# A change to a kernel

A Trainium2 kernel in raw Bass. Each change is traced through the code before it is run; then its result is given, and at the end why.

## The inputs

From the reference program:

~~~python
D_MODEL = 1024
BATCH = 1
SEQ = 256
DEPTH = 1
D_MIX = D_MODEL
D_A = D_MIX // 2
D_B = D_MIX - D_A
HEAD_CH = 64
N_HEADS_A = D_A // HEAD_CH
N_HEADS_B = D_B // HEAD_CH
CONV_A_WIDTH = 3
CONV_B_WIDTH = 31
D_IN = 3 * D_A + 2 * D_B
N_GROUPS = 4
EXPERTS_PER_GROUP = 8
N_EXPERTS = N_GROUPS * EXPERTS_PER_GROUP
TOP_K_IN_GROUP = 2
D_EXPERT = D_MODEL // 2
EPS = 1e-6
DEPTH_2 = 2
CHUNK = 64
HEAD_DIM = 64
H_A = 8
LEFT_CHUNKS = 8
REL_MAX = 256
H_B = 4
H_C = 8
H_IDX = 4
D_IDX = 64
TOPK_MAX = 256
H_X = 4
MEM_LEN = 256
D_FF = -(-8 * D_MODEL // (3 * 256)) * 256
QB = 128
ROPE_THETA = 10000.0
W_A = H_A * HEAD_DIM
W_B = H_B * 2 * HEAD_DIM
W_C = H_C * HEAD_DIM
IN_SPLITS = (W_A, W_A, W_A, W_B, W_B, W_B, W_C, W_C, W_C, H_IDX * D_IDX, D_IDX, H_IDX, 3 * D_MODEL)
N_IN = 3 * W_A + 3 * W_B + 3 * W_C + H_IDX * D_IDX + D_IDX + H_IDX + 3 * D_MODEL
REL_TABLE = CHUNK + REL_MAX
_drawn_inputs = setup_inputs
def setup_inputs(seed=0):
    out = dict(first_inputs(seed))
    for name, value in second_inputs(seed + 1).items():
        if name != "x":
            out[name + "_2"] = value
    return out
def setup_inputs(seed=0):
    import zlib
    import numpy as np
    out = dict(_drawn_inputs(seed))
    spreads = {}
    factors = {'b_route_group': 8.0, 'b_route_expert': 3.048, 'norm_cross_2': 6.014, 'mem_norm_2': 4.153}
    for name, (base, spread) in spreads.items():
        noise = np.random.default_rng([zlib.crc32(name.encode()), seed]).standard_normal(out[name].shape)
        drawn = base * np.exp(spread * noise) if base else spread * noise
        out[name] = __import__('jax').numpy.asarray(drawn.astype(out[name].dtype))
    for name, factor in factors.items():
        out[name] = (out[name] * factor).astype(out[name].dtype)
    return out
~~~

## The kernel

This version passes the check below. Parts that the changes do not touch are left out, as marked.

~~~python
from contextlib import ExitStack
import numpy as np
import concourse.bass as bass
from concourse import mybir
F32 = mybir.dt.float32
F32R = mybir.dt.float32r
I32 = mybir.dt.int32
ALU = mybir.AluOpType
ACT = mybir.ActivationFunctionType
AX = mybir.AxisListType
P = 128
SEQ = 256
D = 1024
KD = D // P
TT = SEQ // P
HALF = 512
D_A = 512
CH = 64
TAPS_A, TAPS_B = 3, 31
PAD_A, PAD_B = 1, 15
EPS = 1e-6
N_GROUPS, PER_GROUP = 4, 8
N_EXPERTS = N_GROUPS * PER_GROUP
PAIRS = N_EXPERTS // 2
D_EXPERT = 512
SLOTS = 64
MAX_PASSES = SEQ // SLOTS
LAYERS = 2
CHUNK = 64
REL = 320
REL_ROW = CHUNK + REL
TOPK = min(256, SEQ // 4)
D_FF = 2816
KF = D_FF // P
SCALE = float(CH) ** -0.5
NEG = -1.0e30
LAYER_LINKS = 124
TAKEN = -3.0e38
RING = 6
RAW = 3
PARTS = 4
PIECE = 4096
DUOS = 4
DUO = 1024
CONST = {}
# ... lines 46 to 51 left out
N_CONST = _at
# ... lines 53 to 68 left out
MIX_PIECES = [("w_in", c) for c in (3, 4, 0, 2, 1)] + [("w_out", 0), ("w_out", 1)]
Q_A, K_A, V_A, Q_B, K_B, V_B, Q_C, K_C, V_C = (("in", 512 * i, 512) for i in range(9))
IDX = ("in", 4608, 324)
GATES = [("in", 4932 + 512 * i, 512) for i in range(6)]
DOWN = [(0, 3), (3, 6), (6, 9), (9, 12), (12, 15), (15, 18), (18, 22)]
LAYER_PIECES = ([Q_A, K_A, V_A, Q_B, K_B, V_B, IDX] + GATES[:2] + [Q_C, K_C, V_C] + GATES[2:]
                + [("up", b) for b in range(3)] + [("out", 0), ("out", 1), ("q_x",), ("kv_x",), ("o_x",)]
                + [("gu", i) for i in range(KF // 2)] + [("down", i) for i in range(len(DOWN))])
N_MIX, N_LAYER = len(MIX_PIECES), len(LAYER_PIECES)
assert N_LAYER % RAW == 0
def is_split(piece):
    return piece[0] == "gu" or (piece[0] == "in" and piece[2] == HALF)
SPLIT_THROUGH = [4 * sum(is_split(p) for p in LAYER_PIECES[:i + 1]) for i in range(N_LAYER)]
DIRECT_THROUGH = [sum(not is_split(p) for p in LAYER_PIECES[:i + 1]) for i in range(N_LAYER)]
N_CHUNKS, N_DIRECT = SPLIT_THROUGH[-1], DIRECT_THROUGH[-1]
LOADS = [2 if p[0] == "gu" else 1 for p in LAYER_PIECES]
EARLY = (["mem0", "mem1", "x0", "x1", "n_mem", "n_mix"] + [f"win{i}" for i in range(5)]
         + ["ln_mean", "ln_var", "heads0", "heads1", "wout0", "wout1", "n_ffn", "tok0", "tok1", "logits", "rank"])
LATE = ["n_final"]
LAST = ["n_last", "out0", "out1"]
UNITS = ([("A", c, t) for c in range(4) for t in range(TT)] + [("B", c, t) for c in range(4) for t in range(TT)]
         + [("C", c, t) for c in range(4) for t in range(TT)] + [("X", c, t) for c in range(2) for t in range(TT)])
N_UNITS = len(UNITS)
ROPES = ["qb", "kb", "idx", "qc", "kc"]
def attention(first, last, extra):
    steps = []
    for s in range(first, last + 2):
        if s < last:
            steps.append(("scores", s))
        steps += extra.get(s, [])
        if first <= s - 1 < last:
            steps.append(("turn", s - 1))
        if first <= s - 2 < last:
            steps.append(("apply", s - 2))
    return steps
def gate_parts(starts, piece, gate):
    return {s + o: [("gates", piece + i, gate + i, o)] for i, s in enumerate(starts) for o in range(4)}
WORK = ([("norm", "mix"), ("lam",), ("proj", 0, "qa"), ("proj", 1, "ka"), ("proj_v", 2, "va"),
# ... lines 107 to 109 left out
        + attention(0, 8, gate_parts((1, 5), 7, 0))
        + [("index", 0), ("index", 1), ("proj", 9, "qc"), ("proj", 10, "kc"), ("rope", 3, "qc"),
           ("proj_v", 11, "vc"), ("rope", 4, "kc")]
        + attention(8, 24, gate_parts((9, 13, 17, 21), 12, 2))
        + [("subln",)] + [("up", 16 + b, b) for b in range(3)]
        + [("out", 19, 0), ("out", 20, 1), ("norm", "cross"), ("cross_q", 21), ("cross_kv", 22)]
        + attention(24, 28, {}) + [("cross_o", 23), ("norm", "ffn")]
        + [("gate_up", 24 + i, i) for i in range(KF // 2)] + [("down",)])
def with_splits(work):
    out, split, used = [], 0, 0
    piece_of = [i for i, p in enumerate(LAYER_PIECES) if is_split(p) for _ in range(4)]
    direct_left = [i for i, p in enumerate(LAYER_PIECES) if not is_split(p)]
    for w in work:
        used += {"proj": 4, "proj_v": 4, "gate_up": 4, "gates": 1}.get(w[0], 0)
        if w[0] == "turn":
            out.append(w)
        while (w[0] not in ("gates", "scores", "apply") and split < N_CHUNKS and split < used + PARTS - 1
               and not (direct_left and direct_left[0] <= piece_of[split] - RAW)):
            out.append(("split", split))
            split += 1
        assert split >= used
        if w[0] != "turn":
            out.append(w)
        if direct_left and w[0] in ("index_proj", "up", "out", "cross_q", "cross_kv", "cross_o"):
            assert direct_left.pop(0) == w[1]
    assert split == used == N_CHUNKS
    return out
WORK_SPLIT = with_splits(WORK)
POOL_CHUNKS = range(SPLIT_THROUGH[8], SPLIT_THROUGH[11])
def low_parts(n, on_pool):
    return sum((j in POOL_CHUNKS) == on_pool for j in range(n + 1))
def tenants(work):
    names = []
    for w in work:
        kind = w[0]
        if kind == "norm":
            names.append(f"l_{w[1]}")
        elif kind in ("proj", "proj_v"):
# ... lines 148 to 163 left out
            names.append(f"out_{w[2]}")
        elif kind == "cross_q":
            names.append("xq")
        elif kind == "cross_kv":
            names.append("xkv")
        elif kind == "cross_o":
            names += ["xo_0", "xo_1"]
        elif kind == "gate_up":
            names.append(f"gu_{w[2]}")
        elif kind == "down":
            names += ["dn_0", "dn_1"]
    return names
def seat(names, before, at):
    units = others = 0
    for name in names:
        assert name not in at, name
        if name.startswith("u_"):
            d, units = units % 3, units + 1
        elif name.startswith("g_"):
            d = 3
        else:
            d, others = others % DUOS, others + 1
        at[name] = (d, before[d])
        before[d] += 1
def build(nc, x, mem, cst, vec1, vec2, relpad, w_in, w_out, w1, w3, w2, w_in_2, w_up_a, w_up_b, w_up_c,
# ... lines 189 to 197 left out
    with ExitStack() as ctx:
        def sb(name, shape, dt=F32):
            return ctx.enter_context(nc.sbuf_tensor(name, shape, dt))
        def sem(name):
            return ctx.enter_context(nc.semaphore(name))
        psum = ctx.enter_context(nc.psum_tensor("psum", [P, DUOS, DUO], F32))
        with ExitStack() as first_block:
            ring = first_block.enter_context(nc.sbuf_tensor("ring", [P, RING, PIECE], F32))
        raw = sb("raw", [P, RAW, PIECE])
        w_hi = sb("w_hi", [P, PARTS, KD * P], F32R)
        w_lo = sb("w_lo", [P, PARTS, KD * P], F32R)
# ... lines 209 to 217 left out
        eps = sb("eps", [P, 1])
        v1 = sb("v1", [P, N_VEC1])
        v2 = sb("v2", [P, N_VEC2])
        big = sb("big", [P, 24 * SEQ])
        qk = sb("qk", [P, 16 * SEQ])
        vals = sb("vals", [P, 2, TT, HALF])
        outs = sb("outs", [P, 3, 4, SEQ])
        win = sb("win", [P, 8, SEQ])
        probs = sb("probs", [P, 3, 2, SEQ])
# ... lines 227 to 235 left out
        def c(name):
            a, b = CONST[name]
            return consts[:, a:b]
        def g1(name):
            a, b = VEC1[name]
            return v1[:, a:b]
        def g2(name):
            a, b = VEC2[name]
            return v2[:, a:b]
        ident = c("ident")
        def view(t, at, *dims):
            n = int(np.prod(dims))
            ap = t[:, at:at + n]
            if len(dims) == 2:
                return ap.rearrange("p (a b) -> p a b", a=dims[0])
            if len(dims) == 3:
                return ap.rearrange("p (a b c) -> p a b c", a=dims[0], b=dims[1])
            return ap
# ... lines 254 to 269 left out
        hidT = view(big, 3840 + 1280, 4, P)
        ysb = view(qk, 0, D)
        gates = view(big, 0, 24, SEQ)
        act = view(big, 0, KF, SEQ)
        heads = {n: view(qk, 4 * SEQ * i, 4, SEQ) for i, n in enumerate(("qa", "ka", "qb", "kb"))}
        heads["qc"], heads["kc"] = heads["qa"], heads["ka"]
        heads["idx"] = qiT
# ... lines 277 to 284 left out
        used = [0]
        def small(*dims):
            n = int(np.prod(dims))
            at = used[0]
            used[0] += n
            assert used[0] <= 1024
            return view(route, at, *dims) if len(dims) > 1 else route[:, at:at + n]
        G, E = N_GROUPS, PER_GROUP
# ... lines 293 to 312 left out
        (consts_in, mem_in, x_in, vec2_in, turned, sq_ready, sums_done, std_ready, h_ready, x_ready,
# ... lines 314 to 316 left out
         w2_done, ysb_ready, scat_done, scat_added, moe_chain,
         lam_dot, lam_exp, rot_done, cos_ready, rope_ready, idx_raw, idx_done, relu_ready, selneg_ready,
         scores_done, rowmax_ready, exp_ready, probs_ready, probsT_done, probsT_ready, attn_done, subln_ready,
         direct_done, chunk_used, w_hi_ready, w_lo_ready, w_lo_pool_ready, h_half, h_hi_ready, h_lo_ready, gates_ready, held, conv_ready, shifted, kx_ready, mixed_ready, silu_ready, layer_chain, last_chain, otok_ready, out_done) = (sem(n) for n in (
            "consts_in mem_in x_in vec2_in turned sq_ready sums_done std_ready h_ready x_ready "
            "dve_chain act_chain pad_ready conv_a_ready gate_b_ready ub_ready yb_raw centred silu_b y_ready "
            "logits_done gexp_ready gneg_ready d12_ready e12_ready member_ready ranks_done passes_ready "
            "credit_moe sel_ready gathered xs_ready w1_done w3_done silu1_ready hid_ready hidT_done hidT_ready "
            "w2_done ysb_ready scat_done scat_added moe_chain "
            "lam_dot lam_exp rot_done cos_ready rope_ready idx_raw idx_done relu_ready selneg_ready "
            "scores_done rowmax_ready exp_ready probs_ready probsT_done probsT_ready attn_done subln_ready "
            "direct_done chunk_used w_hi_ready w_lo_ready w_lo_pool_ready h_half h_hi_ready h_lo_ready gates_ready held conv_ready shifted kx_ready mixed_ready silu_ready layer_chain last_chain otok_ready out_done").split())
        def duo(name):
            return psum[:, seats[name][0], :]
        def enter(eng, name, l=0):
            d, n = seats[name]
            eng.wait_ge(duo_free[d], l * layer_tenancies[d] + n + 1)
        def freed(eng, name, l=0):
            d, n = seats[name]
            eng.wait_ge(duo_free[d], l * layer_tenancies[d] + n + 2)
        def free_of(name):
            return duo_free[seats[name][0]]
        def slot_of(i):
            return ring[:, i % RING, :]
        def done_piece(eng, i):
            eng.wait_ge(piece_done, i + 1)
        def arrived(eng, i):
            eng.wait_ge(ring_full[i % RING], (i // RING + 1) * 16)
        def raw_of(i):
            return raw[:, i % RAW, :]
        def raw_arrived(eng, i, l):
            so_far = sum(LOADS[j] for j in range(i % RAW, i + 1, RAW))
            a_layer = sum(LOADS[j] for j in range(i % RAW, N_LAYER, RAW))
            eng.wait_ge(raw_full[i % RAW], (l * a_layer + so_far) * 16)
        def product_done(eng, i, l):
            if is_split(LAYER_PIECES[i]):
                eng.wait_ge(chunk_used, l * N_CHUNKS + SPLIT_THROUGH[i] + PARTS)
            else:
                eng.wait_ge(direct_done, l * N_DIRECT + DIRECT_THROUGH[i] + RAW)
        def parts_ready(eng, n, l):
            if n in POOL_CHUNKS:
                eng.wait_ge(w_lo_pool_ready, l * len(POOL_CHUNKS) + low_parts(n, True))
            else:
                eng.wait_ge(w_lo_ready, l * (N_CHUNKS - len(POOL_CHUNKS)) + low_parts(n, False))
        def low_part(eng, n, l):
            eng.wait_ge(w_hi_ready, l * N_CHUNKS + n + 1)
            if eng is nc.gpsimd:
                eng.sem_inc(held, 1)
            return eng.tensor_tensor(chunk_part(w_lo, n), chunk_raw(n), chunk_part(w_hi, n).bitcast(F32), ALU.subtract)
        def raw_free(eng, i, l):
            before, back = (i - RAW, 0) if i >= RAW else (i - RAW + N_LAYER, 1)
            if is_split(LAYER_PIECES[before]):
                assert not back
                parts_ready(eng, SPLIT_THROUGH[before] - 1, l)
            else:
                eng.wait_ge(direct_done, l * N_DIRECT + DIRECT_THROUGH[before] + RAW - back * N_DIRECT)
        def chunk_source(n):
            i = next(j for j in range(N_LAYER) if SPLIT_THROUGH[j] > n)
            return i, n - (SPLIT_THROUGH[i] - 4)
        def chunk_raw(n):
            i, o = chunk_source(n)
            whole = view(raw_of(i), 0, KD, HALF)
            return whole[:, 2 * o:2 * o + 2, :] if is_values(i) else whole[:, :, o * P:(o + 1) * P]
        def is_values(i):
            return LAYER_PIECES[i] in (V_A, V_B, V_C)
        def chunk_part(parts, n):
            i, _ = chunk_source(n)
            dims = (2, HALF) if is_values(i) else (KD, P)
            return view(parts[:, n % PARTS, :], 0, *dims)
        def linker(eng, chain, per=0, index=0):
            linked = [0]
            def link(ins):
                linked[0] += 1
                ins.then_inc(chain, 1)
                eng.wait_ge(chain, index * per + linked[0])
            return link, linked
        def moe_ap(w):
            return w.rearrange("l e (k p) n -> (l e) p k n", p=P)
        w1_v, w3_v, w2_v = moe_ap(w1), moe_ap(w3), moe_ap(w2)
        def expert_cols(ap, q):
            return ap[:, :, bass.ds(q * 2, 2)].unsqueeze(3).broadcast_to([P, TT, 2, SLOTS])
        def unit_aps(u):
            kind, cc, qt = UNITS[u]
            nk = SEQ if kind == "X" else P * (qt + 1)
            if kind == "X":
                q, k = qx, kx
            else:
                q, k = {"A": (heads["qa"], heads["ka"]), "B": (heads["qb"], heads["kb"]),
                        "C": (heads["qc"], heads["kc"])}[kind]
            return kind, cc, qt, nk, q, k
# ... lines 407 to 421 left out
            def load_pair(q, n):
                for at, done, src, k in ((0, w1_done, w1_v, KD), (2, w3_done, w3_v, KD), (4, w2_done, w2_v, 4)):
                    sp.wait_ge(done, n + 1)
                    for e in range(2):
                        sp.dma_start(view(ring[:, at + e, :], 0, k, PIECE // k),
                                     src[bass.ds(q * 2 + e, 1)].rearrange("a p k n -> (a p) k n")
                                     ).then_inc(moe_full[at + e], 16)
# ... lines 429 to 452 left out
                    def rows(w, k):
                        return w[bass.ds(l, 1)].rearrange("a (k p) n -> (a p) k n", p=P)
# ... lines 455 to 483 left out
        def _(pe):
            mm = pe.matmul
            def transpose_tokens(names, src):
                for half, name in enumerate(names):
                    enter(pe, name)
                    to = view(duo(name), 0, 4, SEQ)
                    for k in range(4):
                        for t in range(TT):
                            kk = half * 4 + k
                            last = pe.transpose(to[:, k, t * P:(t + 1) * P], src[:, t, kk * P:(kk + 1) * P], ident)
                    last.then_inc(turned, 1)
            def sums(name, mean, source, chunks, l=0):
                enter(pe, name, l)
                for k in range(chunks):
                    last = mm(duo(name)[:, 0:SEQ], mean, source[:, k, :], start=(k == 0), stop=(k == chunks - 1))
                last.then_inc(sums_done, 1)
            def project(w, name, rhs, done, l=0, chunks=4, k_chunks=KD, width=HALF):
                enter(pe, name, l)
                w = view(w, 0, k_chunks, width)
                to = view(duo(name), 0, 4, SEQ)
                for o in range(chunks):
                    for k in range(k_chunks):
                        last = mm(to[:, o, :], w[:, k, o * P:(o + 1) * P], rhs[:, k, :],
                                  start=(k == 0), stop=(k == k_chunks - 1))
                last.then_inc(done, 1)
# ... lines 509 to 522 left out
            def split_project(i, name, l):
                enter(pe, name, l)
                for o in range(4):
                    halves = {0: l * 4, 24: l * 4 + 2}.get(i) if o == 0 else None
                    split_chunk(i, o, view(duo(name), 0, 4, SEQ)[:, o, :], l, halves)
# ... lines 528 to 633 left out
            pe.wait_ge(sq_ready, 6)
            sums("n_final", c("mean_model"), sq, KD)
            pe.sem_inc(chunk_used, PARTS)
            pe.sem_inc(direct_done, RAW)
            with pe.Fori(0, LAYERS) as l:
                norm_no = 0
                for w in WORK:
# ... lines 641 to 710 left out
                    elif kind == "scores":
# ... lines 712 to 718 left out
                            pe.wait_ge(rope_ready, l * 5 + 5)
                        elif u == 24:
                            freed(pe, "xkv", l)
                        enter(pe, f"u_{u}", l)
                        for r in range(2):
                            rows = slice(64 * r, 64 * r + 64)
                            last = mm(duo(f"u_{u}")[:, r * 512:r * 512 + nk], qb[rows, cc, qt * P:(qt + 1) * P],
# ... lines 726 to 765 left out
                    elif kind == "up":
# ... lines 767 to 775 left out
                        for half in range(2):
                            enter(pe, f"up_{b}_{half}", l)
                            to = view(duo(f"up_{b}_{half}"), 0, 4, SEQ)
                            for o in range(4):
                                oo = half * 4 + o
                                for k in range(4):
                                    last = mm(to[:, o, :], wu[:, k, oo * P:(oo + 1) * P], outs[:, b, k, :],
                                              start=(k == 0), stop=(k == 3))
                        last.then_inc(direct_done, 1)
                    elif kind == "out":
                        if w[2] == 0:
                            pe.wait_ge(mixed_ready, l + 1)
                        raw_arrived(pe, w[1], l)
                        project(raw_of(w[1]), f"out_{w[2]}", hT, direct_done, l)
                    elif kind == "cross_q":
                        raw_arrived(pe, w[1], l)
                        project(raw_of(w[1]), "xq", hT, direct_done, l, chunks=2, width=SEQ)
                    elif kind == "cross_kv":
                        i = w[1]
                        raw_arrived(pe, i, l)
                        enter(pe, "xkv", l)
# ... lines 797 to 799 left out
                            for k in range(KD):
                                mm(to[:, o, :], wk[:, k, o * P:(o + 1) * P], memT[:, k, :],
                                   start=(k == 0), stop=(k == KD - 1))
                        for t in range(TT):
                            for k in range(KD):
                                last = mm(to[:, 2 + t, :], memT[:, k, t * P:(t + 1) * P], wk[:, k, SEQ:2 * SEQ],
                                          start=(k == 0), stop=(k == KD - 1))
                        last.then_inc(direct_done, 1)
                    elif kind == "cross_o":
                        i = w[1]
# ... lines 810 to 812 left out
                        for half in range(2):
                            enter(pe, f"xo_{half}", l)
                            to = view(duo(f"xo_{half}"), 0, 4, SEQ)
                            for o in range(4):
                                oo = half * 4 + o
                                for k in range(2):
                                    last = mm(to[:, o, :], wo[:, k, oo * P:(oo + 1) * P], ox[:, k, :],
                                              start=(k == 0), stop=(k == 1))
                        last.then_inc(direct_done, 1)
                    elif kind == "gate_up":
                        split_project(w[1], f"gu_{w[2]}", l)
                    elif kind == "down":
                        for half in range(2):
                            enter(pe, f"dn_{half}", l)
                        for j, (a, b) in enumerate(DOWN):
                            i = 35 + j
                            raw_arrived(pe, i, l)
                            wd = view(raw_of(i), 0, b - a, D)
                            for f in range(a, b):
                                freed(pe, f"gu_{f // 2}", l)
                                for oo in range(8):
                                    last = mm(view(duo(f"dn_{oo // 4}"), 0, 4, SEQ)[:, oo % 4, :],
                                              wd[:, f - a, oo * P:(oo + 1) * P], act[:, f, :],
                                              start=(f == 0 and oo % 2 == 0), stop=(f == KF - 1),
                                              skip_group_check=True)
                            last.then_inc(direct_done, 1)
            pe.wait_ge(sq_ready, 6 + 4 * LAYERS + 1)
            sums("n_last", c("mean_model"), sq, KD)
            pe.wait_ge(h_ready, 4 + 3 * LAYERS + 1)
# ... lines 842 to 847 left out
        def _(act_e):
            nca = nc.scalar
            def f(out_ap, in_ap, func, **kw):
                return nca.activation(out_ap, in_ap, func, **kw)
            def copy(out_ap, in_ap):
                return nca.activation(out_ap, in_ap, ACT.Copy)
            def root(name, sums_no, l=0, per=0):
                act_e.wait_ge(sums_done, l * per + sums_no)
                return f(std[:], duo(name)[:, 0:SEQ], ACT.Sqrt, bias=eps[:])
# ... lines 857 to 924 left out
            with act_e.Fori(0, LAYERS) as l:
                norm_no = 0
                for w in WORK_SPLIT:
                    kind = w[0]
                    if kind == "split":
                        n = w[1]
                        i, o = chunk_source(n)
                        if o == 0:
                            raw_arrived(act_e, i, l)
                        act_e.wait_ge(chunk_used, l * N_CHUNKS + n + 1)
                        copy(chunk_part(w_hi, n), chunk_raw(n)).then_inc(w_hi_ready, 1)
                    elif kind == "norm":
                        name = f"l_{w[1]}"
# ... lines 938 to 1000 left out
                        act_e.wait_ge(idx_done, l * 2 + t + 1)
                        f(relu[t][:, :, 0:nk], view(duo(f"i_{t}"), 0, 4, SEQ)[:, :, 0:nk], ACT.Relu, scale=SCALE
                          ).then_inc(relu_ready, 1)
                    elif kind == "subln":
                        freed(act_e, "u_15", l)
                        act_e.wait_ge(rope_ready, l * 5 + 5)
                        f(sq[:, 0:4], outs[:, 1], ACT.Square).then_inc(sq_ready, 1)
                        act_e.wait_ge(sums_done, l * 4 + 8 + 2)
                        f(sq[:, 4:8], view(duo("subln"), 0, 4, SEQ), ACT.Sqrt, bias=eps[:]).then_inc(std_ready, 1)
                    elif kind == "cross_q":
                        product_done(act_e, w[1], l)
                        copy(qx, view(duo("xq"), 0, 2, SEQ)).then_inc(free_of("xq"), 1)
                    elif kind == "cross_kv":
                        product_done(act_e, w[1], l)
                        copy(kx, view(duo("xkv"), 0, 2, SEQ)).then_inc(kx_ready, 1)
                        copy(vx, view(duo("xkv"), 512, TT, SEQ)).then_inc(free_of("xkv"), 1)
                    elif kind == "gate_up":
                        i = w[2]
                        product_done(act_e, w[1], l)
                        if i >= 2:
                            freed(act_e, f"gu_{i - 2}", l)
                        f(probs[:, i % 2], view(duo(f"gu_{i}"), 0, 2, SEQ), ACT.Silu).then_inc(silu_ready, 1)
            act_e.wait_ge(x_ready, LAYERS + 1)
            f(sq[:], xT[:], ACT.Square).then_inc(sq_ready, 1)
            root("n_last", 8 + 4 * LAYERS + 1).then_inc(std_ready, 1)
            for t in range(TT):
                act_e.wait_ge(turned, 7 + t)
                copy(otok[:, t, :], duo(f"out{t}")).then_inc(otok_ready, 1)
        @block.vector
        def _(v):
            link, linked = linker(v, dve_chain)
            def wide(ap, shape):
                return ap.broadcast_to(shape)
            def norm(name, std_no, src, gain, dst, l=0, per=0, halves=False):
                v.wait_ge(std_ready, l * per + std_no)
                link(v.reciprocal(rstd[:], std[:]))
                for k in range(KD):
                    last = v.scalar_tensor_tensor(dst[:, k, :], src[:, k, :], gain[:, k:k + 1], rstd[:], ALU.mult, ALU.mult)
                    if k == 0:
                        last.then_inc(free_of(name), 1)
                    if k == 3 and halves:
                        last.then_inc(h_half, 1)
                last.then_inc(h_ready, 1)
            v.memset(eps[:], EPS).then_inc(pad_ready, 1)
            v.memset(ua, 0.0).then_inc(pad_ready, 1)
            v.memset(ub, 0.0).then_inc(pad_ready, 1)
            v.wait_ge(consts_in, 32)
# ... lines 1048 to 1112 left out
            def bc(ap, n):
                return ap.broadcast_to([P, TT, n])
            def first_of(dst, values_ap, peak, tmp, tmp_max, n):
                order = c("first")[:, 0:n].unsqueeze(1).broadcast_to([P, TT, n])
                link(v.tensor_tensor(tmp, values_ap, bc(peak, n), ALU.is_equal))
                link(v.tensor_tensor(tmp, tmp, order, ALU.mult))
                link(v.tensor_reduce(tmp_max, tmp, AX.X, ALU.max))
                link(v.tensor_tensor(dst, tmp, bc(tmp_max, n), ALU.is_equal))
# ... lines 1121 to 1189 left out
            with v.Fori(0, LAYERS) as l:
                link, linked = linker(v, layer_chain, LAYER_LINKS, l)
                for w in WORK_SPLIT:
# ... lines 1193 to 1213 left out
                        link(v.tensor_tensor(lam[:, 3:4], g2("subln"), g2("one_less"), ALU.mult))
# ... lines 1215 to 1288 left out
                        v.sem_inc(free_of("subln"), 1)
# ... lines 1290 to 1317 left out
                    elif kind == "gate_up":
                        i = w[2]
                        v.wait_ge(silu_ready, l * (KF // 2) + i + 1)
                        v.tensor_tensor(act[:, 2 * i:2 * i + 2, :], probs[:, i % 2], view(duo(f"gu_{i}"), 512, 2, SEQ),
                                        ALU.mult).then_inc(free_of(f"gu_{i}"), 1)
                    elif kind == "down":
                        product_done(v, N_LAYER - 1, l)
                        v.tensor_tensor(xT[:, 0:4], xT[:, 0:4], view(duo("dn_0"), 0, 4, SEQ), ALU.add
                                        ).then_inc(free_of("dn_0"), 1)
                        freed(v, "dn_0", l)
                        v.tensor_tensor(xT[:, 4:8], xT[:, 4:8], view(duo("dn_1"), 0, 4, SEQ), ALU.add).then_inc(x_ready, 1)
                        v.wait_ge(x_ready, l + 2)
                        v.sem_inc(free_of("dn_1"), 1)
# ... lines 1331 to 1364 left out
    for to in range(P):
# ... lines 1366 to 1378 left out
def kernel(x, norm_mix_g, w_in, conv_a_w, conv_b_w, conv_b_bias, ln_b_g, ln_b_b, beta_a, beta_b, w_out,
# ... lines 1380 to 1385 left out
    def cols(a):
        a = np.asarray(a)
        a = a.reshape(-1, a.shape[-1] // P, P)
        return np.transpose(a, (2, 0, 1)).reshape(P, -1)
    def rows(a):
        a = np.asarray(a).reshape(1, -1)
        return np.broadcast_to(a, (P, a.shape[1]))
# ... lines 1393 to 1415 left out
    args = [nc.dram_tensor(n, a.shape, mybir.dt.from_np(a.dtype), kind="ExternalInput").ap() for n, a in arrays.items()]
    out = nc.dram_tensor("out", (1, SEQ, D), F32, kind="ExternalOutput").ap()
# ... lines 1418 to 1420 left out
~~~

## The check

Each version is built for the chip and then run in the instruction-level simulator with its race detector on. The run must end, and the outputs must be finite and agree with the reference within bounds. A version can fail by a data race, a semaphore race, a deadlock, NaN or inf, wrong values, a read of memory that it has not written, or a refusal by the build. The simulator fills memory that was never written with NaN and refuses most reads of bytes that still belong to an earlier tile.

## Change 1, to the kernel above

~~~diff
--- before.py
+++ after.py
@@ -72,15 +72,20 @@
 GATES = [("in", 4932 + 512 * i, 512) for i in range(6)]
 DOWN = [(0, 3), (3, 6), (6, 9), (9, 12), (12, 15), (15, 18), (18, 22)]
 LAYER_PIECES = ([Q_A, K_A, V_A, Q_B, K_B, V_B, IDX] + GATES[:2] + [Q_C, K_C, V_C] + GATES[2:]
-                + [("up", b) for b in range(3)] + [("out", 0), ("out", 1), ("q_x",), ("kv_x",), ("o_x",)]
+                + [("up", b) for b in range(3)] + [("out", 0), ("out", 1), ("kv_x",), ("q_x",), ("o_x",)]
                 + [("gu", i) for i in range(KF // 2)] + [("down", i) for i in range(len(DOWN))])
 N_MIX, N_LAYER = len(MIX_PIECES), len(LAYER_PIECES)
 assert N_LAYER % RAW == 0
 def is_split(piece):
-    return piece[0] == "gu" or (piece[0] == "in" and piece[2] == HALF)
-SPLIT_THROUGH = [4 * sum(is_split(p) for p in LAYER_PIECES[:i + 1]) for i in range(N_LAYER)]
+    return piece[0] in ("gu", "down") or (piece[0] == "in" and piece[2] == HALF)
+def chunks_of(piece):
+    if not is_split(piece):
+        return 0
+    return DOWN[piece[1]][1] - DOWN[piece[1]][0] if piece[0] == "down" else 4
+SPLIT_THROUGH = [sum(chunks_of(p) for p in LAYER_PIECES[:i + 1]) for i in range(N_LAYER)]
 DIRECT_THROUGH = [sum(not is_split(p) for p in LAYER_PIECES[:i + 1]) for i in range(N_LAYER)]
 N_CHUNKS, N_DIRECT = SPLIT_THROUGH[-1], DIRECT_THROUGH[-1]
+LAST_CHUNKS = N_CHUNKS - SPLIT_THROUGH[N_LAYER - RAW - 1]
 LOADS = [2 if p[0] == "gu" else 1 for p in LAYER_PIECES]
 EARLY = (["mem0", "mem1", "x0", "x1", "n_mem", "n_mix"] + [f"win{i}" for i in range(5)]
          + ["ln_mean", "ln_var", "heads0", "heads1", "wout0", "wout1", "n_ffn", "tok0", "tok1", "logits", "rank"])
@@ -110,17 +115,17 @@
         + attention(0, 8, gate_parts((1, 5), 7, 0))
         + [("index", 0), ("index", 1), ("proj", 9, "qc"), ("proj", 10, "kc"), ("rope", 3, "qc"),
            ("proj_v", 11, "vc"), ("rope", 4, "kc")]
-        + attention(8, 24, gate_parts((9, 13, 17, 21), 12, 2))
+        + attention(8, 24, {**gate_parts((9, 13, 17, 21), 12, 2), 25: [("square_b",)]})
         + [("subln",)] + [("up", 16 + b, b) for b in range(3)]
-        + [("out", 19, 0), ("out", 20, 1), ("norm", "cross"), ("cross_q", 21), ("cross_kv", 22)]
+        + [("out", 19, 0), ("out", 20, 1), ("cross_k", 21), ("norm", "cross"), ("cross_v", 21), ("cross_q", 22)]
         + attention(24, 28, {}) + [("cross_o", 23), ("norm", "ffn")]
-        + [("gate_up", 24 + i, i) for i in range(KF // 2)] + [("down",)])
+        + [("gate_up", 24 + i, i) for i in range(KF // 2)] + [("down", k) for k in range(KF)] + [("down_add",)])
 def with_splits(work):
     out, split, used = [], 0, 0
-    piece_of = [i for i, p in enumerate(LAYER_PIECES) if is_split(p) for _ in range(4)]
+    piece_of = [i for i, p in enumerate(LAYER_PIECES) for _ in range(chunks_of(p))]
     direct_left = [i for i, p in enumerate(LAYER_PIECES) if not is_split(p)]
     for w in work:
-        used += {"proj": 4, "proj_v": 4, "gate_up": 4, "gates": 1}.get(w[0], 0)
+        used += {"proj": 4, "proj_v": 4, "gate_up": 4, "gates": 1, "down": 1}.get(w[0], 0)
         if w[0] == "turn":
             out.append(w)
         while (w[0] not in ("gates", "scores", "apply") and split < N_CHUNKS and split < used + PARTS - 1
@@ -130,7 +135,7 @@
         assert split >= used
         if w[0] != "turn":
             out.append(w)
-        if direct_left and w[0] in ("index_proj", "up", "out", "cross_q", "cross_kv", "cross_o"):
+        if direct_left and w[0] in ("index_proj", "up", "out", "cross_v", "cross_q", "cross_o"):
             assert direct_left.pop(0) == w[1]
     assert split == used == N_CHUNKS
     return out
@@ -164,14 +169,14 @@
             names.append(f"out_{w[2]}")
         elif kind == "cross_q":
             names.append("xq")
-        elif kind == "cross_kv":
+        elif kind == "cross_k":
             names.append("xkv")
         elif kind == "cross_o":
             names += ["xo_0", "xo_1"]
         elif kind == "gate_up":
             names.append(f"gu_{w[2]}")
         elif kind == "down":
-            names += ["dn_0", "dn_1"]
+            names += ["dn_0", "dn_1"] if w[1] == 0 else []
     return names
 def seat(names, before, at):
     units = others = 0
@@ -218,6 +223,9 @@
         eps = sb("eps", [P, 1])
         v1 = sb("v1", [P, N_VEC1])
         v2 = sb("v2", [P, N_VEC2])
+        with ExitStack() as feed_forward:
+            act_parts = feed_forward.enter_context(nc.sbuf_tensor("act_parts", [P, 2, 24, SEQ], F32R))
+        act_hi, act_lo = act_parts[:, 0], act_parts[:, 1]
         big = sb("big", [P, 24 * SEQ])
         qk = sb("qk", [P, 16 * SEQ])
         vals = sb("vals", [P, 2, TT, HALF])
@@ -270,7 +278,6 @@
         hidT = view(big, 3840 + 1280, 4, P)
         ysb = view(qk, 0, D)
         gates = view(big, 0, 24, SEQ)
-        act = view(big, 0, KF, SEQ)
         heads = {n: view(qk, 4 * SEQ * i, 4, SEQ) for i, n in enumerate(("qa", "ka", "qb", "kb"))}
         heads["qc"], heads["kc"] = heads["qa"], heads["ka"]
         heads["idx"] = qiT
@@ -317,7 +324,7 @@
          w2_done, ysb_ready, scat_done, scat_added, moe_chain,
          lam_dot, lam_exp, rot_done, cos_ready, rope_ready, idx_raw, idx_done, relu_ready, selneg_ready,
          scores_done, rowmax_ready, exp_ready, probs_ready, probsT_done, probsT_ready, attn_done, subln_ready,
-         direct_done, chunk_used, w_hi_ready, w_lo_ready, w_lo_pool_ready, h_half, h_hi_ready, h_lo_ready, gates_ready, held, conv_ready, shifted, kx_ready, mixed_ready, silu_ready, layer_chain, last_chain, otok_ready, out_done) = (sem(n) for n in (
+         direct_done, chunk_used, w_hi_ready, w_lo_ready, w_lo_pool_ready, act_hi_ready, act_lo_ready, h_half, h_hi_ready, h_lo_ready, gates_ready, held, conv_ready, shifted, kx_ready, mixed_ready, silu_ready, layer_chain, last_chain, otok_ready, out_done) = (sem(n) for n in (
             "consts_in mem_in x_in vec2_in turned sq_ready sums_done std_ready h_ready x_ready "
             "dve_chain act_chain pad_ready conv_a_ready gate_b_ready ub_ready yb_raw centred silu_b y_ready "
             "logits_done gexp_ready gneg_ready d12_ready e12_ready member_ready ranks_done passes_ready "
@@ -325,7 +332,7 @@
             "w2_done ysb_ready scat_done scat_added moe_chain "
             "lam_dot lam_exp rot_done cos_ready rope_ready idx_raw idx_done relu_ready selneg_ready "
             "scores_done rowmax_ready exp_ready probs_ready probsT_done probsT_ready attn_done subln_ready "
-            "direct_done chunk_used w_hi_ready w_lo_ready w_lo_pool_ready h_half h_hi_ready h_lo_ready gates_ready held conv_ready shifted kx_ready mixed_ready silu_ready layer_chain last_chain otok_ready out_done").split())
+            "direct_done chunk_used w_hi_ready w_lo_ready w_lo_pool_ready act_hi_ready act_lo_ready h_half h_hi_ready h_lo_ready gates_ready held conv_ready shifted kx_ready mixed_ready silu_ready layer_chain last_chain otok_ready out_done").split())
         def duo(name):
             return psum[:, seats[name][0], :]
         def enter(eng, name, l=0):
@@ -352,29 +359,31 @@
             if is_split(LAYER_PIECES[i]):
                 eng.wait_ge(chunk_used, l * N_CHUNKS + SPLIT_THROUGH[i] + PARTS)
             else:
-                eng.wait_ge(direct_done, l * N_DIRECT + DIRECT_THROUGH[i] + RAW)
-        def parts_ready(eng, n, l):
+                eng.wait_ge(direct_done, l * N_DIRECT + DIRECT_THROUGH[i])
+        def parts_ready(eng, n, l, before=0):
             if n in POOL_CHUNKS:
                 eng.wait_ge(w_lo_pool_ready, l * len(POOL_CHUNKS) + low_parts(n, True))
             else:
-                eng.wait_ge(w_lo_ready, l * (N_CHUNKS - len(POOL_CHUNKS)) + low_parts(n, False))
+                eng.wait_ge(w_lo_ready, (l - before) * (N_CHUNKS - len(POOL_CHUNKS)) + low_parts(n, False) + LAST_CHUNKS)
         def low_part(eng, n, l):
             eng.wait_ge(w_hi_ready, l * N_CHUNKS + n + 1)
             if eng is nc.gpsimd:
                 eng.sem_inc(held, 1)
             return eng.tensor_tensor(chunk_part(w_lo, n), chunk_raw(n), chunk_part(w_hi, n).bitcast(F32), ALU.subtract)
         def raw_free(eng, i, l):
-            before, back = (i - RAW, 0) if i >= RAW else (i - RAW + N_LAYER, 1)
+            before = (i - RAW) % N_LAYER
             if is_split(LAYER_PIECES[before]):
-                assert not back
-                parts_ready(eng, SPLIT_THROUGH[before] - 1, l)
+                parts_ready(eng, SPLIT_THROUGH[before] - 1, l, int(i < RAW))
             else:
-                eng.wait_ge(direct_done, l * N_DIRECT + DIRECT_THROUGH[before] + RAW - back * N_DIRECT)
+                assert i >= RAW
+                eng.wait_ge(direct_done, l * N_DIRECT + DIRECT_THROUGH[before])
         def chunk_source(n):
             i = next(j for j in range(N_LAYER) if SPLIT_THROUGH[j] > n)
-            return i, n - (SPLIT_THROUGH[i] - 4)
+            return i, n - (SPLIT_THROUGH[i] - chunks_of(LAYER_PIECES[i]))
         def chunk_raw(n):
             i, o = chunk_source(n)
+            if LAYER_PIECES[i][0] == "down":
+                return view(raw_of(i), o * D, KD, P)
             whole = view(raw_of(i), 0, KD, HALF)
             return whole[:, 2 * o:2 * o + 2, :] if is_values(i) else whole[:, :, o * P:(o + 1) * P]
         def is_values(i):
@@ -634,7 +643,6 @@
             pe.wait_ge(sq_ready, 6)
             sums("n_final", c("mean_model"), sq, KD)
             pe.sem_inc(chunk_used, PARTS)
-            pe.sem_inc(direct_done, RAW)
             with pe.Fori(0, LAYERS) as l:
                 norm_no = 0
                 for w in WORK:
@@ -719,6 +727,7 @@
                             pe.wait_ge(rope_ready, l * 5 + 5)
                         elif u == 24:
                             freed(pe, "xkv", l)
+                            freed(pe, "xq", l)
                         enter(pe, f"u_{u}", l)
                         for r in range(2):
                             rows = slice(64 * r, 64 * r + 64)
@@ -790,7 +799,7 @@
                     elif kind == "cross_q":
                         raw_arrived(pe, w[1], l)
                         project(raw_of(w[1]), "xq", hT, direct_done, l, chunks=2, width=SEQ)
-                    elif kind == "cross_kv":
+                    elif kind == "cross_k":
                         i = w[1]
                         raw_arrived(pe, i, l)
                         enter(pe, "xkv", l)
@@ -800,6 +809,7 @@
                             for k in range(KD):
                                 mm(to[:, o, :], wk[:, k, o * P:(o + 1) * P], memT[:, k, :],
                                    start=(k == 0), stop=(k == KD - 1))
+                    elif kind == "cross_v":
                         for t in range(TT):
                             for k in range(KD):
                                 last = mm(to[:, 2 + t, :], memT[:, k, t * P:(t + 1) * P], wk[:, k, SEQ:2 * SEQ],
@@ -822,20 +832,22 @@
                     elif kind == "gate_up":
                         split_project(w[1], f"gu_{w[2]}", l)
                     elif kind == "down":
-                        for half in range(2):
-                            enter(pe, f"dn_{half}", l)
-                        for j, (a, b) in enumerate(DOWN):
-                            i = 35 + j
-                            raw_arrived(pe, i, l)
-                            wd = view(raw_of(i), 0, b - a, D)
-                            for f in range(a, b):
-                                freed(pe, f"gu_{f // 2}", l)
-                                for oo in range(8):
-                                    last = mm(view(duo(f"dn_{oo // 4}"), 0, 4, SEQ)[:, oo % 4, :],
-                                              wd[:, f - a, oo * P:(oo + 1) * P], act[:, f, :],
-                                              start=(f == 0 and oo % 2 == 0), stop=(f == KF - 1),
-                                              skip_group_check=True)
-                            last.then_inc(direct_done, 1)
+                        k = w[1]
+                        n = SPLIT_THROUGH[34] + k
+                        if k == 0:
+                            enter(pe, "dn_0", l)
+                            enter(pe, "dn_1", l)
+                        if k % 2 == 0:
+                            pe.wait_ge(act_lo_ready, l * (KF // 2) + k // 2 + 1)
+                        parts_ready(pe, n, l)
+                        hi, lo = chunk_part(w_hi, n), chunk_part(w_lo, n)
+                        for o in range(KD):
+                            to = view(duo(f"dn_{o // 4}"), 0, 4, SEQ)[:, o % 4, :]
+                            mm(to, hi[:, o, :], act_hi[:, k, :], start=(k == 0), stop=False, skip_group_check=True)
+                            mm(to, hi[:, o, :], act_lo[:, k, :], start=False, stop=False, skip_group_check=True)
+                            last = mm(to, lo[:, o, :], act_hi[:, k, :], start=False, stop=(k == KF - 1),
+                                      skip_group_check=True)
+                        last.then_inc(chunk_used, 1)
             pe.wait_ge(sq_ready, 6 + 4 * LAYERS + 1)
             sums("n_last", c("mean_model"), sq, KD)
             pe.wait_ge(h_ready, 4 + 3 * LAYERS + 1)
@@ -1001,16 +1013,17 @@
                         act_e.wait_ge(idx_done, l * 2 + t + 1)
                         f(relu[t][:, :, 0:nk], view(duo(f"i_{t}"), 0, 4, SEQ)[:, :, 0:nk], ACT.Relu, scale=SCALE
                           ).then_inc(relu_ready, 1)
-                    elif kind == "subln":
+                    elif kind == "square_b":
                         freed(act_e, "u_15", l)
                         act_e.wait_ge(rope_ready, l * 5 + 5)
                         f(sq[:, 0:4], outs[:, 1], ACT.Square).then_inc(sq_ready, 1)
+                    elif kind == "subln":
                         act_e.wait_ge(sums_done, l * 4 + 8 + 2)
                         f(sq[:, 4:8], view(duo("subln"), 0, 4, SEQ), ACT.Sqrt, bias=eps[:]).then_inc(std_ready, 1)
                     elif kind == "cross_q":
                         product_done(act_e, w[1], l)
                         copy(qx, view(duo("xq"), 0, 2, SEQ)).then_inc(free_of("xq"), 1)
-                    elif kind == "cross_kv":
+                    elif kind == "cross_v":
                         product_done(act_e, w[1], l)
                         copy(kx, view(duo("xkv"), 0, 2, SEQ)).then_inc(kx_ready, 1)
                         copy(vx, view(duo("xkv"), 512, TT, SEQ)).then_inc(free_of("xkv"), 1)
@@ -1018,8 +1031,10 @@
                         i = w[2]
                         product_done(act_e, w[1], l)
                         if i >= 2:
-                            freed(act_e, f"gu_{i - 2}", l)
+                            act_e.wait_ge(act_lo_ready, l * (KF // 2) + i - 1)
                         f(probs[:, i % 2], view(duo(f"gu_{i}"), 0, 2, SEQ), ACT.Silu).then_inc(silu_ready, 1)
+                        freed(act_e, f"gu_{i}", l)
+                        copy(act_hi[:, 2 * i:2 * i + 2, :], probs[:, i % 2]).then_inc(act_hi_ready, 1)
             act_e.wait_ge(x_ready, LAYERS + 1)
             f(sq[:], xT[:], ACT.Square).then_inc(sq_ready, 1)
             root("n_last", 8 + 4 * LAYERS + 1).then_inc(std_ready, 1)
@@ -1041,6 +1056,7 @@
                     if k == 3 and halves:
                         last.then_inc(h_half, 1)
                 last.then_inc(h_ready, 1)
+            v.sem_inc(w_lo_ready, LAST_CHUNKS)
             v.memset(eps[:], EPS).then_inc(pad_ready, 1)
             v.memset(ua, 0.0).then_inc(pad_ready, 1)
             v.memset(ub, 0.0).then_inc(pad_ready, 1)
@@ -1318,9 +1334,12 @@
                     elif kind == "gate_up":
                         i = w[2]
                         v.wait_ge(silu_ready, l * (KF // 2) + i + 1)
-                        v.tensor_tensor(act[:, 2 * i:2 * i + 2, :], probs[:, i % 2], view(duo(f"gu_{i}"), 512, 2, SEQ),
+                        v.tensor_tensor(probs[:, i % 2], probs[:, i % 2], view(duo(f"gu_{i}"), 512, 2, SEQ),
                                         ALU.mult).then_inc(free_of(f"gu_{i}"), 1)
-                    elif kind == "down":
+                        v.wait_ge(act_hi_ready, l * (KF // 2) + i + 1)
+                        v.tensor_tensor(act_lo[:, 2 * i:2 * i + 2, :], probs[:, i % 2],
+                                        act_hi[:, 2 * i:2 * i + 2, :].bitcast(F32), ALU.subtract).then_inc(act_lo_ready, 1)
+                    elif kind == "down_add":
                         product_done(v, N_LAYER - 1, l)
                         v.tensor_tensor(xT[:, 0:4], xT[:, 0:4], view(duo("dn_0"), 0, 4, SEQ), ALU.add
                                         ).then_inc(free_of("dn_0"), 1)
~~~

### Trace

1. The hunks, in order:
   - Pieces: `kv_x` becomes piece 21 and `q_x` piece 22. `down` becomes split. `chunks_of` and `LAST_CHUNKS` are new.
   - Work list: `square_b` is an extra at 25, `cross_kv` becomes `cross_k` and `cross_v`, and `down` becomes 22 steps plus `down_add`.
   - `with_splits` counts chunks per piece and pops `cross_v`. `tenants` seats `xkv` at `cross_k` and `dn_0/dn_1` at the first `down`.
   - Memory: `act_parts` `[P, 2, 24, SEQ]` F32R, overlaid; `act` is removed.
   - Semaphores: `act_hi_ready` and `act_lo_ready` are added, `direct_done` loses its `RAW` credit, and `w_lo_ready` gains a `LAST_CHUNKS` credit.
   - `raw_free`, `chunk_source` and `chunk_raw` are extended to `down`.
   - PE: `freed(pe, "xq", l)`, the split K/V products, and the three-product `down` in PSUM duos `dn_0` and `dn_1`.
   - ACT: `square_b`, waits in `gate_up`, and a copy into `act_hi`.
   - DVE: the credit, an in-place product in `probs`, a subtraction into `act_lo`, and `down_add`.

2. Piece counts. There are 7+2+3+4 = 16 pieces, then 3+5 = 24, then 11 = 35, then 7 = 42, so 42 % 3 = 0 and `SPLIT_THROUGH[34]` is the base of the `down` chunks. Pieces 39, 40 and 41 hold 3, 3 and 4 chunks, so `LAST_CHUNKS` is 10. The direct pieces are 6 and 16 to 23; the pops run 6, 16, 17, 18, 19, 20, then `cross_v` 21, `cross_q` 22 and `cross_o` 23. The assertion holds.

3. Can the first loads of a layer pass too early or never? Let M be the count of chunks outside `POOL_CHUNKS`. For l=0, i=0, `before` is 39 and the wait is (0-1)·M + (M-7) + 10 = 3. For i=2 it is -M + M + 10 = 10. `v.sem_inc(w_lo_ready, LAST_CHUNKS)` supplies 10 before any DVE wait. For l=1, i=0 the wait is (M-7)+10, which is 10 plus every low part through piece 39. The low part follows `w_hi_ready`, so both readers of the raw slot have finished. The loads close.

4. Direct waits. `pe.sem_inc(direct_done, RAW)` goes, and both waits on it in `product_done` and `raw_free` drop `+ RAW`. Pieces 0 to 2 now follow split pieces, so `assert i >= RAW` holds. The counts match.

5. Does `act_parts` take space, or overwrite something live? It has 2·24·256·4 = 49,152 bytes per partition. Its stack closes before `big` (24,576), `qk` (16,384) and `vals` (8,192) are allocated, a total of 49,152, as `ring` does before its overlay. Thus `act_hi` covers `big`, and `act_lo` covers `qk` and `vals`. Cross attention's PE reads precede the FFN products in PE order, and the Trainium skill's TensorE page states that MATMULs complete in program order. The placement of some views is in omitted lines, so no claim is made for them.

6. The `gate_up` handshake. For i=0 ACT writes `probs[:, 0]` and raises `silu_ready`; DVE multiplies in place and releases `gu_0`; ACT passes `freed(act_e, "gu_0", l)` and writes `act_hi[:, 0:2]`; DVE waits for `act_hi_ready` 1 and subtracts into `act_lo`. For i=2 ACT waits for `act_lo_ready` 1, the last reader of `probs[:, 0]`. For i=10 it waits for 9. No access of either slot is left unordered, including the DVE product and subtraction, which are separated by the ACT round trip. PE waits for `act_lo_ready` k//2+1, at the last pair 11, before reading pair 10. F32R outputs of ACT and DVE have the same form as `w_hi` and `w_lo`.

7. Can the added splits deadlock? Before `gate_up` 10, lookahead can place `down` chunks 0 and 1 on ACT. Chunk 1 asks `chunk_used` for two more than the `down` base, including the 4 initial credits, so it needs the second chunk of `gate_up` 10 to be consumed. PE can consume that before ACT's Silu of unit 10. Later `down` splits come after ACT's last `act_hi` copy, so PE's `down` can progress. This closes on the printed counts.

8. K/V reorder. `cross_k` groups occupy the first bank of the two-bank duo `xkv`, and `cross_v` the second, each group running k=0 to 7 without interruption. ACT now copies `qx` after `vx`; `freed(pe, "xq", l)` covers that later write before unit 24. `square_b` waits for `u_15` and `rope_ready`, as the old `subln` did. The omitted lines of `tenants` and any PE rebinding of `wk` or `to` remain unseen.

9. `down` raw chunks. `view(raw_of(i), o * D, KD, P)` takes 1,024 elements at o·1,024; the last piece ends at 4,096 = `PIECE`. For output block o, the weights are columns o·128 onward, as in the removed line. Indices are right.

10. `down` accumulation flags. `view(duo("dn_0"), 0, 4, SEQ)` gives each o 256 FP32 values, 1 KiB. So o=0 and o=1 share one 2 KiB bank, as do 2 and 3, 4 and 5, 6 and 7. The removed line had `start=(f == 0 and oo % 2 == 0)`: one clear per bank. The new line has `start=(k == 0)` for every o. Is this harmless because each o issues three products in a row?

11. Run the bank of o=0 and o=1. At k=0, o=0 starts, clears the bank's bits, and writes hi·act_hi; the next two products add. Then o=1 starts. The Trainium skill's PSUM page states that `first_mm` clears the written bits of the whole 2 KiB bank over the written quadrants, not the data. Block 0 keeps its sum with its bits clear, while block 1 sets its own.

12. At k=1, o=0, the first product has `start=False` and finds clear bits, so it overwrites the complete k=0 sum and sets the bits. Its two other products add. At k=11 and k=21 everything adds. Block 0 therefore holds k=1 to 21 only, and block 1 holds k=0 to 21. The same happens to blocks 2, 4 and 6. The groups stay open across all 22 k, unlike step 8's uninterrupted groups.

13. The consequence is finite: `down_add` adds a sum lacking one of 22 contraction chunks, for 512 of the 1,024 model channels, in both layers. The loss is a whole term, far larger than a rounding difference. `skip_group_check=True` is on all three products, so the group check is switched off for them.

14. Weighing. The loads, credits, `probs` slots and new operands close on printed lines, apart from the omitted placements. The flag fault is certain on every schedule, since PE order alone decides it, and no unordered access or unmet wait was found before it. The forecast is finite wrong values through the even `down` blocks.

Verdict before the run: it gives wrong values (chance of passing: 4 in 100).

### Result

The version failed with a data race.

~~~text
RaceCondition: Single-core race (core 0)
WRITE(w_hi) without proper synchronization with prior op READ(w_hi) which is PE instruction #4958, but this WRITE is only synchronized with PE instructions through #4932.
Prior Instruction I-5351 :  PE Matmult out=[dt.float32@psum_set:[[4096, 128], [1, 256]]] in=[dt.float32r@act_parts_set+11264:[[12288, 128], [1, 256]], dt.float32r@w_hi_set:[[4096, 128], [1, 128]]] start_tensor_calc=False stop_tensor_calc=False tile_size=(128, 128) tile_position=(0, 0) 
Current Instruction I-5561 : ACT Activation wait:S[chunk_used]>=R[Activation_tmp_5558] out=[dt.float32r@w_hi_set:[[4096, 128], [1, 1024]]] in=[dt.float32@raw_set:[[12288, 128], [512, 8], [1, 128]], 0, 1, 0] func=ActivationFunctionType.Copy  update:S[w_hi_ready]++1
~~~

## Trying a fix

The message has ACT rewriting `w_hi` slot 0 while PE #4958 reads it. The read's offset 11264 is 44·256, so it is `act_lo[:, 20]`, used with chunk 104+20 = 124. The write is layer 1's chunk 0. `down` raises `N_CHUNKS` from 104 to 126, no multiple of `PARTS`, while slots stay `n % PARTS`. The wait for 126+1, less 4 credits, covers chunks through 122, ending at #4932; 24 matmuls of chunk 123 and two more give #4958. Chunk 1 has the same slip. The first four waits must name each slot's last user: bases 3, 4, 1, 2. Correcting the wait leaves every increment on its matmul, unlike padding the count. Steps 10 to 12 also found the separate bank-clearing fault in `down`; its start flag is mended too.

~~~diff
--- before.py
+++ after.py
@@ -844,5 +844,5 @@
                         for o in range(KD):
                             to = view(duo(f"dn_{o // 4}"), 0, 4, SEQ)[:, o % 4, :]
-                            mm(to, hi[:, o, :], act_hi[:, k, :], start=(k == 0), stop=False, skip_group_check=True)
+                            mm(to, hi[:, o, :], act_hi[:, k, :], start=(k == 0 and o % 2 == 0), stop=False, skip_group_check=True)
                             mm(to, hi[:, o, :], act_lo[:, k, :], start=False, stop=False, skip_group_check=True)
                             last = mm(to, lo[:, o, :], act_hi[:, k, :], start=False, stop=(k == KF - 1),
@@ -944,5 +944,5 @@
                         if o == 0:
                             raw_arrived(act_e, i, l)
-                        act_e.wait_ge(chunk_used, l * N_CHUNKS + n + 1)
+                        act_e.wait_ge(chunk_used, l * N_CHUNKS + (n if n >= PARTS else (n - N_CHUNKS) % PARTS) + 1)
                         copy(chunk_part(w_hi, n), chunk_raw(n)).then_inc(w_hi_ready, 1)
                     elif kind == "norm":
~~~

Layer 1's chunks 0 and 1 now wait for 129 and 130, which cover chunks 124 and 125; layer 0's waits never exceed the 4 credits. PE's `down` needs no next-layer split, so no cycle arises. `w_lo` follows through `w_hi_ready`. One clear per bank keeps the even blocks' k=0 sums. The remaining risk is a hidden overlap of `act_parts` with views placed on left-out lines, or another race at the layer boundary; the printed orders favour a pass. Chance of passing: 84 in 100.

The patched version passed the check.

The run confirms that the two edits together pass; it tested neither alone, and the patched version was not run on a chip. The wait edit cures the slot reuse; it gives up ACT's early overwrite for chunks 0 and 1 of layer 1, and no part of the change. "layer 0's waits never exceed the 4 credits" holds for its first four; chunk 4 waits for 5. "every increment on its matmul" leaves out `pe.sem_inc(chunk_used, PARTS)`.

## Why change 1 failed

The rule, from the code: buffers are chosen by `n % PARTS`, restarting from n = 0 in each layer, so a wait that counts back `PARTS` chunks protects reuse only if `N_CHUNKS` is a multiple of `PARTS`. Before the change 104 % 4 = 0 protected these lines.

A chip would be harmed on an unlucky schedule: the Trainium skill's architecture page says engines run in parallel and order only through semaphores, so PE can multiply by the next layer's weights. Not run.

The trace in hindsight. Step 7 is where the reuse should have been counted. It tests the splits for deadlock inside one layer, ends "This closes on the printed counts", and never compares each `w_hi` write with its slot's last reader across the layer edge. Its count of the lookahead is also one short: at `gate_up` 10 `used` is 104, so `split < used + PARTS - 1` places chunks through 106, which are `down` chunks 0, 1 and 2, before ACT's Silu; chunk 2 waits for 107, the third chunk of `gate_up` 10, which PE can consume by the same argument. Step 2 checks "42 % 3 = 0" for the raw ring but not `N_CHUNKS % PARTS` for the parts ring. Step 14's "no unordered access or unmet wait was found" inherits the gap.

Steps 10 to 12 hold: a start for every o clears its bank neighbour's bits. The patched version removes it with `k == 0 and o % 2 == 0`. The race was reported instead, so no run showed the wrong values.

To carry over. When a change alters the number of chunks per loop trip in a ring indexed by chunk modulo depth, recompute that number modulo the depth and check the first waits of the second trip against each slot's last reader in the first.
